# A change to a kernel

A Trainium2 kernel in Tile. Each change is traced through the code before it is run; then its result is given, and at the end why.

## The inputs

From the reference program:

~~~python
D_MODEL = 1024
BATCH = 1
SEQ = 256
DEPTH = 1
GRID_W = 64
CTX_LEN = 256
HEAD_DIM = 64
EPS = 1e-6
ATTN_HEADS = 8
ATTN_KV_HEADS = 2
ATTN_GROUP = ATTN_HEADS // ATTN_KV_HEADS
ATTN_WIDTH = ATTN_HEADS * HEAD_DIM
ATTN_KV_WIDTH = ATTN_KV_HEADS * HEAD_DIM
Q_BLOCK = 128
ROPE_THETA = 10000.0
HYENA_WIDTH = 256
HYENA_ORDER = 2
HYENA_SHORT = 3
HYENA_BANDS = 16
HYENA_POS_DIM = 1 + 2 * HYENA_BANDS
HYENA_FILTER_HIDDEN = 64
HYENA_DECAY_TARGET = 1e-2
HYENA_FAST_DECAY = 0.3
HYENA_SLOW_DECAY = 1.5
RWKV_HEADS = 4
RWKV_WIDTH = RWKV_HEADS * HEAD_DIM
RWKV_DECAY_RANK = 64
RWKV_ICLR_RANK = 64
RWKV_GATE_RANK = 128
RWKV_GN_EPS = 64e-5
RWKV_SPLITS = (RWKV_WIDTH, RWKV_WIDTH, RWKV_WIDTH, 2 * RWKV_DECAY_RANK, 2 * RWKV_ICLR_RANK, RWKV_GATE_RANK)
RWKV_PROJ = 3 * RWKV_WIDTH + 2 * RWKV_DECAY_RANK + 2 * RWKV_ICLR_RANK + RWKV_GATE_RANK
LRU_WIDTH = 256
LRU_BLOCKS = 4
LRU_BLOCK = LRU_WIDTH // LRU_BLOCKS
LRU_CONV = 4
LRU_C = 8.0
N_BRANCH = 4
N_GROUPS = 4
~~~

The reference program's inputs, by name, type and shape:

~~~text
x: float32 [1, 256, 1024]
c: float32 [1, 1024]
ctx: float32 [1, 256, 1024]
c_ctx: float32 [1024]
ada_w: float32 [1, 1024, 6144]
ada_b: float32 [1, 6144]
w_in: float32 [1, 1024, 7296]
q_norm: float32 [1, 64]
k_norm: float32 [1, 64]
hy_conv_w: float32 [1, 3, 768]
hy_conv_b: float32 [1, 768]
hy_f1: float32 [1, 33, 64]
hy_fb1: float32 [1, 64]
hy_f2: float32 [1, 64, 64]
hy_fb2: float32 [1, 64]
hy_f3: float32 [1, 64, 1024]
hy_skip: float32 [1, 2, 256]
rw_mu: float32 [1, 2, 1152]
rw_w0: float32 [1, 2, 256]
rw_w2: float32 [1, 2, 64, 256]
rw_a0: float32 [1, 2, 256]
rw_a2: float32 [1, 2, 64, 256]
rw_g2: float32 [1, 128, 256]
rw_k_k: float32 [1, 256]
rw_k_a: float32 [1, 256]
rw_r_k: float32 [1, 4, 64]
rw_ln_w: float32 [1, 256]
rw_ln_b: float32 [1, 256]
lru_conv_w: float32 [1, 4, 256]
lru_conv_b: float32 [1, 256]
lru_wa: float32 [1, 2, 4, 64, 64]
lru_ba: float32 [1, 2, 256]
lru_wx: float32 [1, 2, 4, 64, 64]
lru_bx: float32 [1, 2, 256]
lru_lambda: float32 [1, 2, 256]
w_br_attn: float32 [1, 512, 1024]
w_br_hyena: float32 [1, 256, 1024]
w_br_rwkv: float32 [1, 256, 1024]
w_br_lru: float32 [1, 256, 1024]
w_out: float32 [1, 1024, 1024]
moe_w_grp: float32 [1, 1024, 4]
moe_b_grp: float32 [1, 4]
moe_w_rt: float32 [1, 1024, 16]
moe_b_rt: float32 [1, 16]
moe_w1: float32 [1, 16, 1024, 512]
moe_w3: float32 [1, 16, 1024, 512]
moe_w2: float32 [1, 16, 512, 1024]
~~~

## The kernel

This version passes the check below. Parts that the changes do not touch are left out, as marked.

~~~python
import math
from contextlib import ExitStack
import numpy as np
import concourse.bass as bass
import concourse.tile as tile
from concourse import mybir
from concourse._compat import with_exitstack
F32 = mybir.dt.float32
F32R = mybir.dt.float32r
I32 = mybir.dt.int32
AF = mybir.ActivationFunctionType
ALU = mybir.AluOpType
AX = mybir.AxisListType
PSUM = bass.MemoryType.PSUM
D = 1024
S = 256
EPS = 1e-6
NE = 16
NSTAT = 2
RANK = [(1, 0, 128), (3, 0, 128), (5, 0, 96), (0, 0, 64), (0, 64, 64), (4, 0, 64), (4, 64, 64), (6, 0, 64),
        (6, 64, 64), (5, 96, 32), (2, 0, 32), (2, 32, 32), (2, 64, 32), (2, 96, 32)]
NGRP = NSTAT + 1 + max(g for g, _, _ in RANK)
assert len(RANK) == NE - NSTAT
NGRP += NGRP % 2
_PV = {}
def _pv_layout():
    off = 0
    for name, n in (
        ("c", 8), ("cc", 8), ("ada_b", 48), ("q_norm", 1), ("k_norm", 1),
        ("hcw", 18), ("hcb", 6), ("fb1", 1), ("fb2", 1), ("skip", 4),
        ("mu", 18), ("w0", 4), ("a0", 4), ("k_k", 2), ("k_a", 2), ("r_k", 2),
        ("ln_w", 2), ("ln_b", 2), ("lcw", 8), ("lcb", 2), ("lba", 4), ("lbx", 4), ("lam", 4),
    ):
        _PV[name] = (off, n)
        off += n
    return off
_NPV = _pv_layout()
def _cols(v):
    return np.ascontiguousarray(v.reshape(-1, 128).T)
def _pack_params(i):
    z = np.zeros(64, np.float32)
    parts = [
        _cols(i["c"]), _cols(i["c_ctx"]), _cols(i["ada_b"]),
        _cols(np.concatenate([i["q_norm"].ravel()] * 2)), _cols(np.concatenate([i["k_norm"].ravel()] * 2)),
        _cols(i["hy_conv_w"]), _cols(i["hy_conv_b"]),
        _cols(np.concatenate([z, i["hy_fb1"].ravel()])), _cols(np.concatenate([i["hy_fb2"].ravel(), z])),
        _cols(i["hy_skip"]), _cols(i["rw_mu"]), _cols(i["rw_w0"]), _cols(i["rw_a0"]),
        _cols(i["rw_k_k"]), _cols(i["rw_k_a"]), _cols(i["rw_r_k"]), _cols(i["rw_ln_w"]), _cols(i["rw_ln_b"]),
        _cols(i["lru_conv_w"]), _cols(i["lru_conv_b"]), _cols(i["lru_ba"]), _cols(i["lru_bx"]), _cols(i["lru_lambda"]),
    ]
    return np.ascontiguousarray(np.concatenate(parts, axis=1), dtype=np.float32)
_CN = {}
_CN_OFF = [0]
def _consts():
    outs = ([], [], [])
    def add(name, a, g=0):
        a = np.asarray(a, np.float32)
        if a.shape[0] < 128:
            a = np.concatenate([a, np.zeros((128 - a.shape[0],) + a.shape[1:], np.float32)])
        a = a.reshape(128, -1)
        _CN[name] = (sum(b.shape[1] for b in outs[g]), a.shape[1])
        outs[g].append(a)
    def add2(name, a):
        add(name, a, 1)
    def add3(name, a):
        add(name, a, 2)
# ... lines 67 to 75 left out
    _FEAT = np.ascontiguousarray(feat.T, dtype=np.float32)
# ... lines 77 to 110 left out
    tt = np.arange(64)
# ... lines 112 to 137 left out
_CONST, _CONSTH, _CONSTL = _consts()
T_Q, T_K, T_V, T_HY, T_R, T_RK, T_RV, T_W1, T_A1, T_G1, T_LG, T_LX, T_GT = (
    0, 4, 5, 6, 12, 14, 16, 18, 19, 20, 21, 23, 25)
def _tile_w_in(w):
    w = w.reshape(D, 7296)
    q = w[:, :512].reshape(D, 2, 4, 64).transpose(0, 2, 1, 3).reshape(D, 512)
    w = np.concatenate([q, w[:, 512:]], 1)
    return np.ascontiguousarray(w.reshape(8, 128, 57, 128).transpose(2, 1, 0, 3).reshape(57, 128, 1024))
def _tile_ada(w):
    return np.ascontiguousarray(w.reshape(8, 128, 12, 512).transpose(2, 1, 0, 3).reshape(12, 128, 4096))
def _blockdiag(i):
    out = np.zeros((128, 2, 2, 2, 128), np.float32)
    for a, name in enumerate(("lru_wa", "lru_wx")):
        w = i[name].reshape(2, 4, 64, 64)
        for d in range(2):
            for n in range(4):
                h = n % 2
                out[h * 64:h * 64 + 64, a, d, n // 2, h * 64:h * 64 + 64] = w[d, n]
    return out.reshape(128, 1024)
def _attn_rows(w):
    return np.ascontiguousarray(w.reshape(2, 4, 64, D).transpose(1, 0, 2, 3).reshape(512, D))
def _filter_pack(i):
    out = np.zeros((128, 1024), np.float32)
    out[:64] = i["hy_f3"].reshape(64, 1024)
    out[64:97, :256] = _FEAT
    out[64:97, 256:320] = i["hy_f1"].reshape(33, 64)
    out[64:128, 320:384] = i["hy_f2"].reshape(64, 64)
    return out
# ... lines 166 to 183 left out
class _Slots:
    def __init__(self, tc):
        self.tc = tc
        self.tag_of = {}
        self.last = {}
    def tile(self, pool, shape, dt, name, tag=None, bufs=1):
        tag = tag or name
        t = pool.tile(shape, dt, name=name, tag=tag, bufs=bufs)
        self.tag_of[t.tensor.name] = (pool.name, tag)
        return t
    def note(self, o, ins):
        n = getattr(getattr(o, "tensor", None), "name", None)
        key = self.tag_of.pop(n, None)
        if key is None:
            return
        if key in self.last:
            self.tc.add_manual_dep(ins.ins, self.last[key].ins.name, mybir.DependencyInfo(
                mybir.DependencyClass.NoSync, mybir.DependencyReason.SCHED_ONLY), reason="slots in order")
        self.last[key] = ins
class _Eng:
    def __init__(self, eng, slots):
        self._e, self._s = eng, slots
    def __getattr__(self, n):
        f = getattr(self._e, n)
        def g(*a, **k):
            r = f(*a, **k)
            self._s.note(k["out"] if "out" in k else a[0], r)
            if k.get("accum_out") is not None:
                self._s.note(k["accum_out"], r)
            return r
        return g
def body(ctx, tc, I, out, dbg=None, upto=None):
    nc = tc.nc
    P = 128
    dbg = dbg or {}
    slots = _Slots(tc)
    V, A, G, T, SP = (_Eng(e, slots) for e in (nc.vector, nc.scalar, nc.gpsimd, nc.tensor, nc.sync))
    mul, add, sub = ALU.mult, ALU.add, ALU.subtract
    def tap(name, ap):
        if name in dbg:
            nc.sync.dma_start(dbg[name], ap)
    def pool(name, stack, side="left", space=None):
        k = {"space": space} if space else {"side": side}
        return stack.enter_context(tc.tile_pool(name=name, bufs=1, **k))
    cp = pool("const", ctx)
    sy, sw, smix, sps = (ctx.enter_context(ExitStack()) for _ in range(4))
    keep = pool("keep", ctx)
    yp = pool("branches", sy)
    wp = pool("wstream", sw)
    mp = pool("mix", smix, side="right")
    ps = pool("psum", sps, space=PSUM)
    RAW, HI = 2, 3
    MA, MB = 7, 4
    B2, B4, O2, O4 = 13, 6, 6, 2
    def alloc(pool_, shape, tag, bufs, dt=F32):
        def f(name, dt=dt):
            return slots.tile(pool_, [P] + shape, dt, name, tag, bufs)
        return f
    b2, b4, b8 = alloc(mp, [512], "b2", B2), alloc(mp, [32, 32], "b4", B4), alloc(mp, [32, 64], "b8", 2)
    o2, o4 = alloc(mp, [512], "o2", O2), alloc(mp, [1024], "o4", O4)
    pj_, mm_, mo_ = alloc(ps, [512], "pj", 2), alloc(ps, [512], "mm", 4), alloc(ps, [512], "mo", 2)
    def pj():
        return pj_("pj")
    def mm():
        return mm_("mm")
    def mo():
        return mo_("mo")
    def act(o, i, f=AF.Copy, **k):
        A.activation(out=o, in_=i, func=f, **k)
    def stt(o, a, s, b, op0=mul, op1=add, eng=V):
        eng.scalar_tensor_tensor(out=o, in0=a, scalar=s, in1=b, op0=op0, op1=op1)
    def ts(o, a, s1, s2=None, op0=mul, op1=add, eng=V):
        if s2 is None:
            eng.tensor_scalar(out=o, in0=a, scalar1=s1, scalar2=None, op0=op0)
        else:
            eng.tensor_scalar(out=o, in0=a, scalar1=s1, scalar2=s2, op0=op0, op1=op1)
    def tt(o, a, b, op=mul, eng=V):
        eng.tensor_tensor(out=o, in0=a, in1=b, op=op)
    def cpy(o, i):
        V.tensor_copy(out=o, in_=i)
    def red(o, i, op=add):
        V.tensor_reduce(out=o, in_=i, axis=AX.X, op=op)
    def mmul(o, l, r, start=True, stop=True, shared=False):
        T.matmul(out=o, lhsT=l, rhs=r, start=start, stop=stop, skip_group_check=shared)
    def small(name, shape, bufs=1, p_=cp, dt=F32):
        return slots.tile(p_, [P] + shape, dt, name, name, bufs)
    NCA = 258
# ... lines 271 to 274 left out
    xin = slots.tile(mp, [P, 4, D], F32, "xin", "b16", 1)
    A.dma_start(xin[:, 0:2], I["ctx"].rearrange("(a p) d -> p a d", p=P))
    A.dma_start(xin[:, 2:4], I["x"].rearrange("(a p) d -> p a d", p=P))
    A.dma_start(cst[:, NCA:], I["cst"][:, NCA:])
    def pc(name):
        o, n = _PV[name]
        return pv[:, o:o + n]
    def cn(name):
        o, n = _CN[name]
        return cst[:, o:o + n]
    ident = cn("ident")
    def tr(o, i):
        T.transpose(out=o, in_=i, identity=ident[:i.shape[0], :i.shape[0]])
    def rsqrt(y, x, tag=""):
        t = small("rsq" + tag, [16], 1)[:, :x.free_size()]
        V.tensor_scalar(out=t.bitcast(I32), in0=x.bitcast(I32), scalar1=1, scalar2=None, op0=ALU.arith_shift_right)
        ts(y.bitcast(I32), t.bitcast(I32), -1.0, float(0x5f3759df))
        for _ in range(3):
            stt(t, y, -0.5, y, mul, mul)
            tt(t, t, x)
            stt(y, t, 1.5, y, add, mul)
    def head_rsqrt(sqs, scale, eps, n, psa, big, tag):
        na = n // 128
        nt = len(sqs)
        pn = psa()
        for i, sq in enumerate(sqs):
# ... lines 301 to 329 left out
    def rawt(more=False):
        if more and extra:
            return extra[0]("raw2")
        return slots.tile(wp, [P, 1024], F32, "raw", "raw", RAW)
# ... lines 334 to 350 left out
    def row(v):
        return rowB[v // 2][:, v % 2]
    def ada_rows():
        for q in range(2):
            rowB[q] = slots.tile(keep, [P, 2, D], F32, f"rowB{q}", f"h0{q}", 1)
# ... lines 356 to 371 left out
    def ada_step(n=1):
        for _ in range(n):
            next(rows_left, None)
# ... lines 375 to 386 left out
    hcx = [[slots.tile(wp if s_ else keep, [P, 8, 256], F32R, f"h{s_}{q}", f"h{s_}{q}", 1) for q in range(2)] for s_ in range(2)]
# ... lines 388 to 398 left out
    def split(w, hf):
        hi = slots.tile(wp, [P, 512], F32R, "whi", "whi", HI)
        lo = slots.tile(wp, [P, 512], F32R, "wlo", "wlo", HI)
        w = w[:, hf * 512:hf * 512 + 512]
        act(hi, w)
        cnt[0] += 1
        tt(lo, w, hi.bitcast(F32), sub, eng=G if cnt[0] % 3 else V)
        return hi, lo
    def proj(tile_i, both):
        w = rawt(True)
        SP.dma_start(w, I["w_in"][tile_i])
        p = pj()
        for hf in range(2):
            hi, lo = split(w, hf)
            for s_ in ((0, 1) if both else (1,)):
                o = p[:, s_ * 256:(s_ + 1) * 256] if both else p[:, 0:256]
                for jj in range(4):
                    j = 4 * hf + jj
                    ws = slice(jj * 128, (jj + 1) * 128)
                    mmul(o, hi[:, ws], hcx[s_][0][:, j], j == 0 and s_ == (0 if both else 1), False, both)
                    mmul(o, hi[:, ws], hcx[s_][1][:, j], False, False, both)
                    mmul(o, lo[:, ws], hcx[s_][0][:, j], False, j == 7, both)
        return p if both else p[:, 0:256]
# ... lines 422 to 425 left out
    def shift_mix(o, p, m, n):
        o3 = o.rearrange("p (n t) -> p n t", n=n)
        p3 = p.rearrange("p (n t) -> p n t", n=n)
        act(o, p, AF.Copy, scale=muc[:, m:m + 1])
        stt(o3[:, :, 1:], p3[:, :, :-1], mu[:, m:m + 1], o3[:, :, 1:])
        stt(o3[:, :, :-1], p3[:, :, 1:], mu[:, 9 + m:10 + m], o3[:, :, :-1])
    rwa = b2("rwa")
    rw2, ra2 = rwa[:, :256], rwa[:, 256:]
    rg2 = slots.tile(mp, [P, 256], F32, "rg2", "rg2", 1)
# ... lines 435 to 448 left out
    vT = [b2(f"vT{i}") for i in range(2)]
# ... lines 450 to 455 left out
    for i in range(2):
        act(kk[i], kT[i], AF.Copy, scale=pc("k_k")[:, i:i + 1])
        sq = b2("sq")
        act(sq, kk[i], AF.Square)
        sqs.append(sq)
    for i, pb in enumerate(head_rsqrt(sqs, 1.0, 1e-12, 512, mm, b8, "r")):
        tt(kk[i], pb, kk[i])
    rT = [slots.tile(mp, [P, 256], F32, f"rT{i}", f"rT{i}", 1) for i in range(2)]
    for i in range(2):
        shift_mix(rT[i], proj(T_R + i, False), i, 1)
    gs = slots.tile(mp, [P, 256], F32, "gs", "gs", 1)
    shift_mix(gs, proj(T_G1, False), 8, 1)
    act(gs, gs, AF.Tanh, scale=0.5)
    ts(gs, gs, 0.5, 0.5)
    fch = [slots.tile(mp, [P, 2, 8], F32, f"f{d}", f"f{d}", 1) for d in range(2)]
    kds = [slots.tile(mp, [P, 256], F32, f"kds{i}", f"kds{i}", 1) for i in range(2)]
    Xs = slots.tile(mp, [P, 32, 2, 64], F32, "Xs", "b16", 1)
    QX = b8("QX").rearrange("p (d h i c) s -> p d h i c s", d=2, i=2, h=2)
    AT1 = slots.tile(mp, [P, 16, 32], F32, "AT1", "at1", 1)
    KR = [[slots.tile(mp, [P, 768], F32, f"kr{d}{i}", "kr", 4) for i in range(2)] for d in range(2)]
    DN = [[None] * 2 for d in range(2)]
    def Kt(d, i, c8):
        o = c8 * 64 if c8 < 4 else 256 + (c8 - 4) * 128
        return KR[d][i][:, o:o + 64]
    def Rt(d, i, c8):
        o = 320 + (c8 - 4) * 128
        return KR[d][i][:, o:o + 64]
    def natural(src, name, big, psa, n=4):
        o = big(name).rearrange("p (a c) -> p a c", a=4)
        pb = psa()
        for a in range(n):
            tr(pb[:, a * 128:(a + 1) * 128], src[:, a * 128:(a + 1) * 128])
        act(o.rearrange("p a c -> p (a c)"), pb)
        return o
    Vn = [natural(vT[i], f"Vn{i}", b2, mm) for i in range(2)]
    vX = [slots.tile(mp, [P, 256], F32, f"vX{i}", f"vX{i}", 1) for i in range(2)]
    for i in range(2):
        cpy(vX[i], vT[i][:, 256:])
    ne = -math.exp(-0.5)
    def unit_keys(i, d):
        c = 2 * d + i
        pz = mm()
        mmul(pz, rw2[64 * d:64 * d + 64, i * 128:(i + 1) * 128], tw[64 * d:64 * d + 64, :])
        lw = b2(f"kt{d}{i}")
        act(lw, pz, AF.Tanh, scale=0.5, bias=hw0[:, c:c + 1])
        ts(lw, lw, 0.5 * ne, 0.5 * ne)
        L = b2("L")
        r_ = slice(None, None, -1) if d else slice(None)
        V.tensor_tensor_scan(out=L[:, r_], data0=cn("rm"), data1=lw[:, r_], initial=0.0, op0=mul, op1=add)
        e_ = 0 if d else 63
        Lc = L.rearrange("p (c t) -> p c t", t=64)
        f = fch[d][:, i]
        if d == 0:
            tt(f[:, 0:7], Lc[:, 0:7, e_], Lc[:, 1:8, e_], add)
            act(f[:, 0:7], f[:, 0:7], AF.Exp, scale=0.5)
        else:
            tt(f[:, 1:4], Lc[:, 1:4, e_], Lc[:, 0:3, e_], add)
            tt(f[:, 5:8], Lc[:, 5:8, e_], Lc[:, 4:7, e_], add)
            tt(f[:, 0:1], Lc[:, 0:1, e_], Lc[:, 7:8, e_], add)
            act(f[:, 0:4], f[:, 0:4], AF.Exp, scale=0.5)
            act(f[:, 5:8], f[:, 5:8], AF.Exp, scale=0.5)
        le = small("le", [8, 1], 2)
        ts(le, Lc[:, :, e_:e_ + 1], -0.5)
        tt(Lc, Lc, le.to_broadcast([P, 8, 64]), add)
        Lm = L
        E3 = b2("E3")
        act(E3, Lm, AF.Exp, scale=-1.0)
        KRx = KR[d][i][:, 256:].rearrange("p (c q t) -> p c q t", c=4, q=2)
        er = b2("er")[:, :256]
# ... lines 525 to 527 left out
        tt(lw, Lm, lw, sub, eng=G)
# ... lines 529 to 534 left out
        act(ta, pa, AF.Tanh, scale=0.5, bias=ha0[:, c:c + 1])
# ... lines 536 to 542 left out
        KN = b4("KN").rearrange("p a b -> p (a b)")
        KN4 = KN.rearrange("p (t q s) -> p t q s", t=4, q=4)
        four = lambda x: x.rearrange("p (t c s) -> p t c s", t=4, c=2)
        tt(KN4[:, :, 0::3], four(kd), four(E3))
        stt(ta, ta, 1.0, kk[i], add, mul)
        stt(KN4[:, :, 1:3], four(ta), -0.5, four(E3), mul, mul)
        return KN
    def unit_products(i, d, KN):
        for h in range(2):
            hs = slice(64 * h, 64 * h + 64)
            m = 16 * d + 8 * i + 4 * h
            pc_, px_, pt_ = mm(), mm(), mm() if d else None
            for c8 in range(8):
                c = c8 % 2
                vs, us = slice(64 * c, 64 * c + 64), slice(64 - 64 * c, 128 - 64 * c)
                kd_, nb_ = (KN[hs, (2 * c8 + q) * 64:(2 * c8 + q) * 64 + 64] for q in (c, 1 - c))
                Kc = Kt(d, i, c8)[hs]
                if c8 < 4:
                    o = slice(c8 * 64, c8 * 64 + 64)
                    mmul(pc_[vs, o], kd_, Kc)
                    mmul(pc_[us, o], *((Kc, nb_) if d else (nb_, Kc)))
                else:
                    k0 = 256 + (c8 - 4) * 128
                    o = slice((c8 - 4) * 128, (c8 - 4) * 128 + 128)
                    KRc = KR[d][i][hs, k0:k0 + 128]
                    mmul(px_[vs, o], kd_, KRc)
                    if d:
                        mmul(px_[us, o.start:o.start + 64], Kc, nb_)
                        mmul(px_[us, o.start + 64:o.stop], nb_, KRc[:, 64:])
                    else:
                        mmul(px_[us, o], nb_, KRc)
                if d:
                    mmul(pt_[us, (c8 // 2) * 32:(c8 // 2) * 32 + 32], nb_, Kc[:, :32])
            mk = cn(f"mask{d}").rearrange("p (c t) -> p c t", c=2).unsqueeze(1).to_broadcast([P, 2, 2, 64])
            p4 = px_.rearrange("p (t c q s) -> p t c q s", t=2, c=2, q=2)
            tt(Xs[:, m:m + 2], pc_[:, :256].rearrange("p (t c s) -> p t c s", t=2, c=2), mk)
            tt(Xs[:, m + 2:m + 4], p4[:, :, :, 0], mk)
            if d:
                tt(AT1[:, m - 16:m - 12], pt_[:, :128].rearrange("p (t s) -> p t s", t=4),
                   cn("late1").unsqueeze(1).to_broadcast([P, 4, 32]))
            tt(QX[:, d, h, i], px_.rearrange("p (c q s) -> p c q s", c=4, q=2)[:, :, 1],
               cn(f"inc{d}").unsqueeze(1).to_broadcast([P, 4, 64]))
        dn = DN[d][i] = b4("dn").rearrange("p a b -> p (a b)").rearrange("p (c k) -> p c k", c=8)
        for c2 in range(2):
            pb = mm()
            for c4 in range(4):
                o = (4 * c2 + c4) * 128
# ... lines 590 to 598 left out
    TT = b8("TT")
# ... lines 600 to 603 left out
        rows = slice(32 * q, 32 * q + 32)
# ... lines 605 to 612 left out
    VA, VB = b4("VA"), b4("VB")
# ... lines 614 to 639 left out
    for c in range(2):
        a0, b0 = 64 * c, 64 * c + 32
        act(TT[a0:a0 + 32, 0:16, 32:64], pO[a0:a0 + 32].rearrange("p (m t) -> p m t", m=16))
        cpy(TT[b0:b0 + 32, 16:32, 0:32], pO[b0:b0 + 32].rearrange("p (m t) -> p m t", m=16))
    order = [[0, 1, 2, 3, 4, 5, 6, 7], [3, 2, 1, 0, 7, 6, 5, 4]]
    Sts = [[slots.tile(mp, [P, 2, 128], F32, f"St{d}{k}", f"St{d}{k}", 1) for k in range(2)] for d in range(2)]
    for d in range(2):
        for k in range(2):
            G.memset(Sts[d][k], 0.0)
    py = mm().rearrange("p (i c s) -> p i c s", i=2, c=4)
    first = True
    for step in range(8):
        st = []
        for d in range(2):
            c8 = order[d][step]
            t_, c = c8 // 2, c8 % 2
            vs, us = slice(64 * c, 64 * c + 64), slice(64 - 64 * c, 128 - 64 * c)
            m0 = 16 * d + t_
            So = Sts[d][step % 2]
            VU = slots.tile(mp, [P, 2, 128], F32, f"VU{d}", f"VU{d}", 2)
            for i in range(2):
                G.tensor_copy(out=VU[vs, i], in_=Vn[i][vs, t_])
            pz = mm()
            for i in range(2):
                for h in range(2):
                    hs = slice(64 * h, 64 * h + 64)
                    mmul(pz[us, i * 128 + 64 * h:i * 128 + 64 * h + 64], Xs[vs, m0 + 8 * i + 4 * h, c, :],
                         Vn[i][vs, t_, hs], i + h == 0, not step, True)
            if step:
                for i in range(2):
                    mmul(pz[us, i * 128:i * 128 + 128], Kt(d, i, c8), So[:, i], False, True, True)
            zs = slots.tile(mp, [P, 2, 128], F32, f"zs{d}", f"zs{d}", 1)
            (act if d else cpy)(zs[us].rearrange("p i v -> p (i v)"), pz[us, :256])
            st.append((c8, c, vs, us, m0, So, VU, zs))
        for d, (c8, c, vs, us, m0, So, VU, zs) in enumerate(st):
            pu = mm()
            for i in range(2):
                for h in range(2):
                    hs = slice(64 * h, 64 * h + 64)
                    mmul(pu[us, i * 128 + 64 * h:i * 128 + 64 * h + 64], TT[us, m0 + 8 * i + 4 * h, :], zs[us, i, hs])
            (act if d else cpy)(VU[us].rearrange("p i v -> p (i v)"), pu[us, :256])
        for d, (c8, c, vs, us, m0, So, VU, zs) in enumerate(st):
            if step < 7:
                pS = mm()
                for i in range(2):
                    for h in range(2):
                        hs = slice(64 * h, 64 * h + 64)
                        mmul(pS[hs, i * 128 + 64 * h:i * 128 + 64 * h + 64], DN[d][i][:, c8, hs], VU[:, i, hs],
                             True, True, True)
                s1 = Sts[d][(step + 1) % 2]
                pS3 = pS[:, :256].rearrange("p (i v) -> p i v", i=2)
                for h in range(2):
                    hs = slice(64 * h, 64 * h + 64)
                    f_ = fch[d][hs, :, c8:c8 + 1].to_broadcast([64, 2, 64])
                    if step:
                        tt(s1[hs, :, hs], pS3[hs, :, hs], So[hs, :, hs], add)
                        tt(s1[hs, :, hs], s1[hs, :, hs], f_)
                    else:
                        tt(s1[hs, :, hs], pS3[hs, :, hs], f_)
            if c8 >= 4:
                for i in range(2):
                    o = py[:, i, c8 - 4, :]
                    mmul(o, So[:, i], Rt(d, i, c8), first, False, True)
                    first = False
                    for h in range(2):
                        hs = slice(64 * h, 64 * h + 64)
                        mmul(o[hs], VU[:, i, hs], QX[:, d, h, i, c8 - 4, :], False, True, True)
    ys = b2("ys")
    act(ys, py.rearrange("p i c s -> p (i c s)"))
    pm = mm()
    mmul(pm, cn("blk"), ys)
    stt(ys, pm, -1.0 / 64, ys)
    sq = b2("sq")
    act(sq, ys, AF.Square)
    rsb = head_rsqrt([sq], 1.0 / 64, 64e-5, 512, mm, b2, "r")[0]
    tt(ys, rsb, ys)
    rk = b2("rk")
# ... lines 717 to 721 left out
    yrw = slots.tile(yp, [P, 2, 256], F32, "yrw", "yrw", 1)
# ... lines 723 to 730 left out
    MAGIC = 12582912.0
# ... lines 732 to 737 left out
    dft3 = dft.rearrange("p (a f) -> p a f", a=2)
    def sine(o, p, b, rows):
        a_ = b2("sin")[rows]
        a, k = a_[:, :256], a_[:, 256:]
        ts(a, p, b, None, add)
        ts(k, a, 1.0 / (2 * math.pi), MAGIC)
        ts(k, k, MAGIC, None, sub)
        stt(a, k, -6.28125, a)
        stt(a, k, -(2 * math.pi - 6.28125), a)
        ts(a, a, 3.1415925, -3.1415925, ALU.min, ALU.max)
        act(o, a, AF.Sin)
# ... lines 749 to 797 left out
    act(l1, l1, AF.Exp, scale=-1.0)
# ... lines 799 to 814 left out
    ylr = slots.tile(yp, [P, 2, 256], F32, "ylr", "ylr", 1)
# ... lines 816 to 819 left out
        act(xc, p, AF.Identity, scale=lcw[:, 2 + i:3 + i], bias=pc("lcb")[:, i:i + 1])
# ... lines 821 to 861 left out
        act(g0, g0, AF.Tanh, scale=math.sqrt(2 / math.pi))
# ... lines 863 to 867 left out
    sq = o2("ksq")
    act(sq, kp, AF.Square)
    kf = o2("kf")
    act(kf, kp, AF.Copy, scale=pc("k_norm"))
    tt(kf, head_rsqrt([sq], 1.0 / 64, EPS, 512, mo, o4, "o")[0], kf)
    rot, rpc, rps = cn("rot"), cn("ropec"), cn("ropes")
    def rope(x):
        pr = mo()[:, :256]
        mmul(pr, rot, x)
        t = o2("rop")[:, :256]
        tt(t, pr, rps)
        tt(x, x, rpc, eng=G)
        tt(x, x, t, add, eng=G)
    rope(kf[:, 256:])
    vs = o2("vs")
    act(vs, proj(T_V, True))
    vn = natural(vs, "vn", o2, mo)
    idf = b4("idft").rearrange("p a b -> p (a b)")
    A.dma_start(idf, I["csth"][:, 1536:2560])
    idf = idf.rearrange("p (f t) -> p f t", f=4)
    z6 = [b2(f"z{q}").rearrange("p (i t) -> p i t", i=2) for q in range(3)]
    hcw = pc("hcw")
    for c in range(6):
        p = proj(T_HY + c, False)
        ada_step()
        z = z6[c // 2][:, c % 2]
        act(z, p, AF.Identity, scale=hcw[:, 6 + c:7 + c], bias=pc("hcb")[:, c:c + 1])
        stt(z[:, 1:], p[:, :-1], hcw[:, c:c + 1], z[:, 1:])
        stt(z[:, :-1], p[:, 1:], hcw[:, 12 + c:13 + c], z[:, :-1])
    yhy = slots.tile(yp, [P, 2, 256], F32, "yhy", "yhy", 1)
    y = z6[0]
    for o in range(2):
# ... lines 900 to 910 left out
        R_, I_ = (q.rearrange("p (f c) -> p f c", f=2) for q in (pR, pI))
# ... lines 912 to 915 left out
        s1, t1 = b2("s1").rearrange("p (f c) -> p f c", f=2), b2("t1").rearrange("p (f c) -> p f c", f=2)
# ... lines 917 to 921 left out
        tt(s0, s0, t0, sub, eng=G)
        tt(s1, s1, t1, add, eng=G)
# ... lines 924 to 929 left out
        for i in range(2):
            stt(yo[:, i], y[:, i], pc("skip")[:, 2 * o + i:2 * o + i + 1], pO[:, i * 256:i * 256 + 256])
        tt(yo, yo, z6[1 + o], eng=G)
        y = yo
    tap("hy", yhy)
    yat = slots.tile(yp, [P, 4, 256], F32, "yat", "yat", 1)
    for i in range(4):
        p = proj(T_Q + i, False)
        ada_step()
        qs = o2("qf")
        q_, sq = qs[:, :256], qs[:, 256:]
        act(sq, p, AF.Square)
        act(q_, p, AF.Copy, scale=pc("q_norm"))
        pq = mo()
        for a in range(2):
            mmul(pq[:, a * 2:a * 2 + 2], sq[:, a * 128:a * 128 + 128], cn("blk2"))
        rqx, rq = small("rqx", [4], 2), small("rq", [4], 2)
        ts(rqx, pq[:, :4], 1.0 / 64, EPS)
        rsqrt(rq, rqx, "o")
        ts(rq, rq, 0.125)
        rope(q_)
        pTs = []
        for h in range(2):
            hs = slice(64 * h, 64 * h + 64)
            pr_ = [o2("prob") for a in range(2)]
            st = small("sst", [2, 4], 3)
            for a in range(2):
                pz = mo()
                mmul(pz, q_[hs, a * 128:a * 128 + 128], kf[hs, :])
                red(st[:, a, 0:1], pz, ALU.max)
                r1 = rq[:, 2 * a + h:2 * a + h + 1]
                stt(st[:, a, 1:2], st[:, a, 0:1], -1.0, r1, mul, mul)
                act(pr_[a], pz, AF.Exp, scale=r1, bias=st[:, a, 1:2], accum_out=st[:, a, 2:3])
                V.reciprocal(out=st[:, a, 3:4], in_=st[:, a, 2:3])
                ts(pr_[a], pr_[a], st[:, a, 3:4], eng=G)
            pT = o4("pT").rearrange("p (k q) -> p k q", k=4)
            for k2 in range(2):
                pt = mo()
                for k_ in range(2):
                    for a in range(2):
# ... lines 970 to 987 left out
    x2 = slots.tile(post, [P, 2, D], F32, "x2", "x2", 1)
    A.dma_start(x2, I["x"].rearrange("(a p) d -> p a d", p=P))
    late = slots.tile(post, [P, _CONSTL.shape[1]], F32, "cstl", "cstl", 1)
    A.dma_start(late, I["cstl"])
    def cl(name):
        o, n = _CN[name]
        return late[:, o:o + n]
    mT = slots.tile(mg, [P, 8, 256], F32, "mT", "mT", 1)
    mh = ml = pw = None
    def w_out_part(j):
        cpy(mh[:, j], mT[:, j])
        tt(ml[:, j], mT[:, j], mh[:, j].bitcast(F32), sub)
        w = rawt()
        SP.dma_start(w, I["w_out"][j * 128:(j + 1) * 128, :])
        for hf in range(2):
            hi, lo = split(w, hf)
            for a in range(2):
                as_ = slice(a * 128, a * 128 + 128)
                o = pw[2 * a + hf]
                mmul(o, mh[:, j, as_], hi, j == 0, False)
                mmul(o, ml[:, j, as_], hi, False, False)
                mmul(o, mh[:, j, as_], lo, False, j == 7)
    k0 = {0: 0, 1: 4, 2: 6, 3: 8}
    for n_, (br, yb, nk) in enumerate(((3, ylr, 2), (2, yrw, 2), (0, yat, 4), (1, yhy, 2))):
        yh, yl, wh, wl = [], [], [], []
        for k2 in range(nk // 2):
            a = slots.tile(mg, [P, 512], F32R, "yh", "yh", 2)
            b = slots.tile(mg, [P, 512], F32R, "yl", "yl", 2)
# ... lines 1016 to 1029 left out
        for m in range(8):
            pg = proj(T_GT + 8 * br + m, False)
            ada_step()
            tg = slots.tile(mg, [P, 256], F32, "tg", "tg", 2)
# ... lines 1034 to 1040 left out
            if n_ == 0:
                stt(mT[:, m], tg, 1.0, pb, add, mul)
            else:
                stt(tg, tg, 1.0, pb, add, mul)
                tt(mT[:, m], mT[:, m], tg, add, eng=V if n_ == 3 else G)
            if n_ == 3:
                if m == 0:
                    mh, ml = (m8(n).rearrange("p (k c) -> p k c", k=8) for n in ("mh", "ml"))
                    pw = [mm() for _ in range(4)]
                w_out_part(m)
    ada_step(32)
    tap("mT", mT)
    for a in range(2):
        for hf in range(2):
            hs = slice(hf * 512, hf * 512 + 512)
            t = slots.tile(mg, [P, 512], F32, "xo", "xo", 2)
            stt(t, pw[2 * a + hf], 0.5, row(0)[:, hs], mul, mul)
            tt(x2[:, a, hs], x2[:, a, hs], t, add)
    tap("x2", x2)
# ... lines 1060 to 1063 left out
    p2 = pool("post2", ctx)
    ps2 = pool("psum2", ctx, space=PSUM)
    hb_, mb_ = alloc(ps2, [512], "hb", 4), alloc(ps2, [512], "mb", 4)
    def hb():
        return hb_("hb")
    def mb():
        return mb_("mb")
# ... lines 1071 to 1073 left out
    h2h, h2l = (slots.tile(p2, [P, 2, 8, 128], F32R, n, n, 1) for n in ("h2h", "h2l"))
# ... lines 1075 to 1079 left out
        for hf in range(2):
# ... lines 1081 to 1091 left out
        hv = h2[:, a].rearrange("p (c j) -> p j c", j=8)
# ... lines 1093 to 1108 left out
    def first_max(x, name):
        mx, e, oh = small(name + "m", [2, 1], 1, p2), small(name + "e", [2, 4], 1, p2), small(name + "o", [2, 4], 1, p2)
        red(mx, x, ALU.max)
        tt(e, x, mx.to_broadcast([P, 2, 4]), ALU.is_equal)
        stt(e, e, -16.0, io4, mul, add)
        ix = small(name + "i", [2, 1], 1, p2)
        red(ix, e, ALU.min)
        tt(oh, e, ix.to_broadcast([P, 2, 4]), ALU.is_equal)
        return mx, oh
# ... lines 1118 to 1176 left out
    lt_, slot = small("late", [2, 16], 1, p2), small("slot", [2, 16], 1, p2)
# ... lines 1178 to 1184 left out
    NP = NGRP // 2
# ... lines 1186 to 1197 left out
    def wtile():
        wn[0] += 1
        if wn[0] <= NSTAT * 6 and wn[0] > MA or (wn[0] > NSTAT * 6 and wn[0] % (MA + MB) >= MA):
            return slots.tile(moeB, [P, 2048], F32, "wB", "wB", MB)
        return slots.tile(moeA, [P, 2048], F32, "wA", "wA", MA)
    def wload(name, e, half):
        w = wtile()
        src = I[name]
        src = src[e] if isinstance(e, int) else src[bass.ds(e, 1)].rearrange("a d n -> (a d) n")
        j = src.shape[0] // 128
        src = src.rearrange("(p j) n -> p j n", j=j)
        jj = j // 2
        SP.dma_start(w.rearrange("p (j n) -> p j n", j=jj), src[:, half * jj:(half + 1) * jj])
        return w
# ... lines 1212 to 1216 left out
    def eid(e):
        if isinstance(e, int):
            return e
        if e not in regs:
            r = e[1]
            regs[e] = nc.values_load(eidi[0:1, r:r + 1], engines=[mybir.EngineType.SP], min_val=0, max_val=NE - 1,
                                     skip_runtime_bounds_check_because="sum over a one-hot of 16 experts")
        return regs[e]
    def subs(o, n):
        if n == 96:
            return [(o, 64), (o + 64, 32)]
        return [(o, n)]
    def gather(gp):
        Dh = slots.tile(p2, [P, 2, 256], F32R, "Dh", "Dh", 2)
        Dw = slots.tile(p2, [P, 2, 256], F32, "Dw", "Dw", 2)
        t = slots.tile(p2, [P, 2, 256], F32, "Dt", "Dt", 1)
# ... lines 1233 to 1250 left out
    def expert_group(g, gT, Dw):
# ... lines 1252 to 1265 left out
        rows = slice(0, used)
        a_ = slots.tile(p2, [P, 512], F32, "act", "act", 2)
# ... lines 1268 to 1272 left out
        aT = slots.tile(p2, [P, 4, 128], F32, "aT", "aT", 2)
# ... lines 1274 to 1277 left out
        cw = small("cw", [1], 2, p2)
        red(cw, pd[:, :256])
        DT = slots.tile(p2, [P, 256], F32R, "DT", "DT", 2)
        ts(DT, pd[:, :256], 0.0, None, ALU.is_gt)
        py_ = [mb() for _ in range(2)]
        ws = [[wload("w2", eid(e), half) for e, _, _ in groups[g]] for half in range(2)]
        for half in range(2):
            for jj in range(2):
                j = 2 * half + jj
                for hf in range(2):
                    for w, (e, o, n) in zip(ws[half], groups[g]):
                        for o_, n_ in subs(o, n):
                            mmul(py_[hf][o_:o_ + n_], aT[:, j, o_:o_ + n_],
                                 w[:, jj * 1024 + hf * 512:jj * 1024 + hf * 512 + 512], j == 0, j == 3)
        yh, yl = (slots.tile(p2, [P, 1024], F32R, n, n, 2) for n in ("yeh", "yel"))
        for hf in range(2):
            hs = slice(hf * 512, hf * 512 + 512)
            yw = slots.tile(p2, [P, 512], F32, "yw", "yw", 2)
            act(yw[rows], py_[hf][rows], AF.Copy, scale=cw[rows])
            cpy(yh[rows, hs], yw[rows])
            tt(yl[rows, hs], yw[rows], yh[rows, hs].bitcast(F32), sub, eng=G)
        return yh, yl, DT, rows
    def scatter(ys_):
        for a in range(2):
            as_ = slice(a * 128, a * 128 + 128)
            for hf in range(2):
                hs = slice(hf * 512, hf * 512 + 512)
                po = mb()
                n = len(ys_)
                for q, (yh, yl, DT, rows) in enumerate(ys_):
                    mmul(po, DT[rows, as_], yh[rows, hs], q == 0, False)
                    mmul(po, DT[rows, as_], yl[rows, hs], False, q == n - 1)
                t = slots.tile(p2, [P, 512], F32, "sct", "sct", 2)
                tt(t, po, row(3)[:, hs])
                tt(x2[:, a, hs], x2[:, a, hs], t, add, eng=G)
# ... lines 1313 to 1321 left out
    with tc.If(over > 0):
# ... lines 1323 to 1329 left out
        for a in range(2):
            hs_ = slots.tile(p2, [P, 8, 128], F32, "yeh", "yeh", 2)
# ... lines 1332 to 1337 left out
        for e in range(NE):
            w13 = [[wload(name, e, half) for half in range(2)] for name in ("w1", "w3")]
            w2_ = [wload("w2", e, half) for half in range(2)]
            for a in range(2):
# ... lines 1342 to 1348 left out
                a_ = slots.tile(p2, [P, 512], F32, "act", "act", 2)
# ... lines 1350 to 1354 left out
                aT = slots.tile(p2, [P, 4, 128], F32, "aT", "aT", 2)
                act(aT.rearrange("p j s -> p (j s)"), pt)
                for hf in range(2):
# ... lines 1358 to 1362 left out
                    t = slots.tile(p2, [P, 512], F32, "sct", "sct", 2)
# ... lines 1364 to 1368 left out
def tile_hybrid_mixers_moe(ctx: ExitStack, tc: tile.TileContext, inputs, out):
    body(ctx, tc, inputs, out)
def kernel(**inputs):
# ... lines 1372 to 1376 left out
    for name, a in prepare(inputs).items():
        a = np.ascontiguousarray(a)
        arrays[f"in_{name}_dram"] = a
        aps[name] = nc.dram_tensor(f"in_{name}_dram", a.shape, mybir.dt.from_np(a.dtype), kind="ExternalInput").ap()
    out = nc.dram_tensor("out_0_dram", (S, D), F32, kind="ExternalOutput").ap()
# ... lines 1382 to 1386 left out
~~~

## The check

Each version is built for the chip and then run in the instruction-level simulator with its race detector on. The run must end, and the outputs must be finite and agree with the reference within bounds. A version can fail by a data race, a semaphore race, a deadlock, NaN or inf, wrong values, a read of memory that it has not written, or a refusal by the build. The simulator fills memory that was never written with NaN and refuses most reads of bytes that still belong to an earlier tile. Tile gives a tile its slot at its first write; tiles of one tag take their slots in the order in which the code first writes them, while other ready work may be reordered; a deadlock over slots is found when the kernel is built. The race detector takes semaphore waits and drains, with what follows from them, as order. Queue order serves between TensorE's matmuls and transposes, except in the row-tile case below; on another engine it does not order a compute instruction's write after an earlier compute instruction's read, whatever the distance. It also counts as data races, when nothing orders them, two engines on one PSUM bank and 32-partition quadrant, reads included; two matmuls from different row tiles of one tiling mode into one bank and quadrant; and two Pool instructions in which different Q7 cores both read or both write the same 16 partitions, the cores being counted from each operand's start partition. A wait on an engine's compute instruction covers its earlier compute instructions. Most reads of SBUF or PSUM bytes last written under another tensor's name are refused, padding included.

## Change 1, to the kernel above

~~~diff
--- before.py
+++ after.py
@@ -234,14 +234,14 @@
     ps = pool("psum", sps, space=PSUM)
     RAW, HI = 2, 3
     MA, MB = 7, 4
-    B2, B4, O2, O4 = 13, 6, 6, 2
+    B2, B4, O2, O4 = 11, 7, 6, 2
     def alloc(pool_, shape, tag, bufs, dt=F32):
         def f(name, dt=dt):
             return slots.tile(pool_, [P] + shape, dt, name, tag, bufs)
         return f
     b2, b4, b8 = alloc(mp, [512], "b2", B2), alloc(mp, [32, 32], "b4", B4), alloc(mp, [32, 64], "b8", 2)
     o2, o4 = alloc(mp, [512], "o2", O2), alloc(mp, [1024], "o4", O4)
-    pj_, mm_, mo_ = alloc(ps, [512], "pj", 2), alloc(ps, [512], "mm", 4), alloc(ps, [512], "mo", 2)
+    pj_, mm_, mo_ = alloc(ps, [512], "pj", 2), alloc(ps, [512], "mm", 3), alloc(ps, [512], "mo", 3)
     def pj():
         return pj_("pj")
     def mm():
@@ -467,7 +467,7 @@
     shift_mix(gs, proj(T_G1, False), 8, 1)
     act(gs, gs, AF.Tanh, scale=0.5)
     ts(gs, gs, 0.5, 0.5)
-    fch = [slots.tile(mp, [P, 2, 8], F32, f"f{d}", f"f{d}", 1) for d in range(2)]
+    fch = small("fch", [2, 2, 8])
     kds = [slots.tile(mp, [P, 256], F32, f"kds{i}", f"kds{i}", 1) for i in range(2)]
     Xs = slots.tile(mp, [P, 32, 2, 64], F32, "Xs", "b16", 1)
     QX = b8("QX").rearrange("p (d h i c) s -> p d h i c s", d=2, i=2, h=2)
@@ -487,7 +487,12 @@
             tr(pb[:, a * 128:(a + 1) * 128], src[:, a * 128:(a + 1) * 128])
         act(o.rearrange("p a c -> p (a c)"), pb)
         return o
-    Vn = [natural(vT[i], f"Vn{i}", b2, mm) for i in range(2)]
+    Vn = b4("Vn").rearrange("p a b -> p (a b)").rearrange("p (t i c) -> p t i c", t=4, i=2)
+    for i in range(2):
+        pb = mm()
+        for a in range(4):
+            tr(pb[:, a * 128:(a + 1) * 128], vT[i][:, a * 128:(a + 1) * 128])
+        act(Vn[:, :, i], pb.rearrange("p (a c) -> p a c", a=4))
     vX = [slots.tile(mp, [P, 256], F32, f"vX{i}", f"vX{i}", 1) for i in range(2)]
     for i in range(2):
         cpy(vX[i], vT[i][:, 256:])
@@ -504,16 +509,14 @@
         V.tensor_tensor_scan(out=L[:, r_], data0=cn("rm"), data1=lw[:, r_], initial=0.0, op0=mul, op1=add)
         e_ = 0 if d else 63
         Lc = L.rearrange("p (c t) -> p c t", t=64)
-        f = fch[d][:, i]
+        f = fch[:, d, i]
         if d == 0:
             tt(f[:, 0:7], Lc[:, 0:7, e_], Lc[:, 1:8, e_], add)
-            act(f[:, 0:7], f[:, 0:7], AF.Exp, scale=0.5)
         else:
-            tt(f[:, 1:4], Lc[:, 1:4, e_], Lc[:, 0:3, e_], add)
-            tt(f[:, 5:8], Lc[:, 5:8, e_], Lc[:, 4:7, e_], add)
-            tt(f[:, 0:1], Lc[:, 0:1, e_], Lc[:, 7:8, e_], add)
-            act(f[:, 0:4], f[:, 0:4], AF.Exp, scale=0.5)
-            act(f[:, 5:8], f[:, 5:8], AF.Exp, scale=0.5)
+            tt(f[:, 0:3], Lc[:, 3:0:-1, e_], Lc[:, 2::-1, e_], add)
+            tt(f[:, 3:4], Lc[:, 0:1, e_], Lc[:, 7:8, e_], add)
+            tt(f[:, 4:7], Lc[:, 7:4:-1, e_], Lc[:, 6:3:-1, e_], add)
+        act(f[:, 0:7], f[:, 0:7], AF.Exp, scale=0.5)
         le = small("le", [8, 1], 2)
         ts(le, Lc[:, :, e_:e_ + 1], -0.5)
         tt(Lc, Lc, le.to_broadcast([P, 8, 64]), add)
@@ -551,7 +554,7 @@
         for h in range(2):
             hs = slice(64 * h, 64 * h + 64)
             m = 16 * d + 8 * i + 4 * h
-            pc_, px_, pt_ = mm(), mm(), mm() if d else None
+            pc_, px_ = mm(), mm()
             for c8 in range(8):
                 c = c8 % 2
                 vs, us = slice(64 * c, 64 * c + 64), slice(64 - 64 * c, 128 - 64 * c)
@@ -572,13 +575,13 @@
                     else:
                         mmul(px_[us, o], nb_, KRc)
                 if d:
-                    mmul(pt_[us, (c8 // 2) * 32:(c8 // 2) * 32 + 32], nb_, Kc[:, :32])
+                    mmul(pc_[us, 256 + (c8 // 2) * 32:288 + (c8 // 2) * 32], nb_, Kc[:, :32])
             mk = cn(f"mask{d}").rearrange("p (c t) -> p c t", c=2).unsqueeze(1).to_broadcast([P, 2, 2, 64])
             p4 = px_.rearrange("p (t c q s) -> p t c q s", t=2, c=2, q=2)
             tt(Xs[:, m:m + 2], pc_[:, :256].rearrange("p (t c s) -> p t c s", t=2, c=2), mk)
             tt(Xs[:, m + 2:m + 4], p4[:, :, :, 0], mk)
             if d:
-                tt(AT1[:, m - 16:m - 12], pt_[:, :128].rearrange("p (t s) -> p t s", t=4),
+                tt(AT1[:, m - 16:m - 12], pc_[:, 256:384].rearrange("p (t s) -> p t s", t=4),
                    cn("late1").unsqueeze(1).to_broadcast([P, 4, 32]))
             tt(QX[:, d, h, i], px_.rearrange("p (c q s) -> p c q s", c=4, q=2)[:, :, 1],
                cn(f"inc{d}").unsqueeze(1).to_broadcast([P, 4, 64]))
@@ -642,68 +645,62 @@
         act(TT[a0:a0 + 32, 0:16, 32:64], pO[a0:a0 + 32].rearrange("p (m t) -> p m t", m=16))
         cpy(TT[b0:b0 + 32, 16:32, 0:32], pO[b0:b0 + 32].rearrange("p (m t) -> p m t", m=16))
     order = [[0, 1, 2, 3, 4, 5, 6, 7], [3, 2, 1, 0, 7, 6, 5, 4]]
-    Sts = [[slots.tile(mp, [P, 2, 128], F32, f"St{d}{k}", f"St{d}{k}", 1) for k in range(2)] for d in range(2)]
-    for d in range(2):
-        for k in range(2):
-            G.memset(Sts[d][k], 0.0)
+    Sts = [slots.tile(mp, [P, 2, 2, 128], F32, f"St{k}", f"St{k}", 1) for k in range(2)]
+    for k in range(2):
+        G.memset(Sts[k], 0.0)
     py = mm().rearrange("p (i c s) -> p i c s", i=2, c=4)
     first = True
+    hv = [slice(0, 64), slice(64, 128)]
     for step in range(8):
+        So, Sn = Sts[step % 2], Sts[(step + 1) % 2]
         st = []
         for d in range(2):
             c8 = order[d][step]
-            t_, c = c8 // 2, c8 % 2
-            vs, us = slice(64 * c, 64 * c + 64), slice(64 - 64 * c, 128 - 64 * c)
-            m0 = 16 * d + t_
-            So = Sts[d][step % 2]
+            c = c8 % 2
             VU = slots.tile(mp, [P, 2, 128], F32, f"VU{d}", f"VU{d}", 2)
-            for i in range(2):
-                G.tensor_copy(out=VU[vs, i], in_=Vn[i][vs, t_])
-            pz = mm()
+            G.tensor_copy(out=VU[hv[c]], in_=Vn[hv[c], c8 // 2])
+            st.append((c8, c8 // 2, hv[c], hv[1 - c], 16 * d + c8 // 2, VU))
+        pz = mm()
+        for d, (c8, t_, vs, us, m0, VU) in enumerate(st):
             for i in range(2):
                 for h in range(2):
-                    hs = slice(64 * h, 64 * h + 64)
-                    mmul(pz[us, i * 128 + 64 * h:i * 128 + 64 * h + 64], Xs[vs, m0 + 8 * i + 4 * h, c, :],
-                         Vn[i][vs, t_, hs], i + h == 0, not step, True)
-            if step:
+                    mmul(pz[us, i * 128 + 64 * h:i * 128 + 64 * h + 64], Xs[vs, m0 + 8 * i + 4 * h, c8 % 2, :],
+                         Vn[vs, t_, i, hv[h]], i + h == 0, not step, True)
+        if step:
+            for d, (c8, t_, vs, us, m0, VU) in enumerate(st):
                 for i in range(2):
-                    mmul(pz[us, i * 128:i * 128 + 128], Kt(d, i, c8), So[:, i], False, True, True)
-            zs = slots.tile(mp, [P, 2, 128], F32, f"zs{d}", f"zs{d}", 1)
-            (act if d else cpy)(zs[us].rearrange("p i v -> p (i v)"), pz[us, :256])
-            st.append((c8, c, vs, us, m0, So, VU, zs))
-        for d, (c8, c, vs, us, m0, So, VU, zs) in enumerate(st):
-            pu = mm()
+                    mmul(pz[us, i * 128:i * 128 + 128], Kt(d, i, c8), So[:, d, i], False, True, True)
+        zs = slots.tile(mp, [P, 2, 128], F32, "zs", "zs", 2)
+        cpy(zs.rearrange("p i v -> p (i v)"), pz[:, :256])
+        pu = mm()
+        for d, (c8, t_, vs, us, m0, VU) in enumerate(st):
             for i in range(2):
                 for h in range(2):
-                    hs = slice(64 * h, 64 * h + 64)
-                    mmul(pu[us, i * 128 + 64 * h:i * 128 + 64 * h + 64], TT[us, m0 + 8 * i + 4 * h, :], zs[us, i, hs])
+                    mmul(pu[us, i * 128 + 64 * h:i * 128 + 64 * h + 64], TT[us, m0 + 8 * i + 4 * h, :], zs[us, i, hv[h]])
+        for d, (c8, t_, vs, us, m0, VU) in enumerate(st):
             (act if d else cpy)(VU[us].rearrange("p i v -> p (i v)"), pu[us, :256])
-        for d, (c8, c, vs, us, m0, So, VU, zs) in enumerate(st):
-            if step < 7:
-                pS = mm()
+        if step < 7:
+            pS = mm().rearrange("p (d i v) -> p d i v", d=2, i=2)
+            for d, (c8, t_, vs, us, m0, VU) in enumerate(st):
                 for i in range(2):
                     for h in range(2):
-                        hs = slice(64 * h, 64 * h + 64)
-                        mmul(pS[hs, i * 128 + 64 * h:i * 128 + 64 * h + 64], DN[d][i][:, c8, hs], VU[:, i, hs],
-                             True, True, True)
-                s1 = Sts[d][(step + 1) % 2]
-                pS3 = pS[:, :256].rearrange("p (i v) -> p i v", i=2)
-                for h in range(2):
-                    hs = slice(64 * h, 64 * h + 64)
-                    f_ = fch[d][hs, :, c8:c8 + 1].to_broadcast([64, 2, 64])
-                    if step:
-                        tt(s1[hs, :, hs], pS3[hs, :, hs], So[hs, :, hs], add)
-                        tt(s1[hs, :, hs], s1[hs, :, hs], f_)
-                    else:
-                        tt(s1[hs, :, hs], pS3[hs, :, hs], f_)
-            if c8 >= 4:
+                        mmul(pS[hv[h], d, i, hv[h]], DN[d][i][:, c8, hv[h]], VU[:, i, hv[h]], True, True, True)
+            for h in range(2):
+                f_ = fch[hv[h], :, :, step:step + 1].to_broadcast([64, 2, 2, 64])
+                o = Sn[hv[h], :, :, hv[h]]
+                if step:
+                    tt(o, pS[hv[h], :, :, hv[h]], So[hv[h], :, :, hv[h]], add)
+                    tt(o, o, f_)
+                else:
+                    tt(o, pS[hv[h], :, :, hv[h]], f_)
+        if step >= 4:
+            for d, (c8, t_, vs, us, m0, VU) in enumerate(st):
                 for i in range(2):
                     o = py[:, i, c8 - 4, :]
-                    mmul(o, So[:, i], Rt(d, i, c8), first, False, True)
+                    mmul(o, So[:, d, i], Rt(d, i, c8), first, False, True)
                     first = False
                     for h in range(2):
-                        hs = slice(64 * h, 64 * h + 64)
-                        mmul(o[hs], VU[:, i, hs], QX[:, d, h, i, c8 - 4, :], False, True, True)
+                        mmul(o[hv[h]], VU[:, i, hv[h]], QX[:, d, h, i, c8 - 4, :], False, True, True)
     ys = b2("ys")
     act(ys, py.rearrange("p i c s -> p (i c s)"))
     pm = mm()
@@ -882,6 +879,20 @@
     vs = o2("vs")
     act(vs, proj(T_V, True))
     vn = natural(vs, "vn", o2, mo)
+    yat = slots.tile(yp, [P, 4, 256], F32, "yat", "yat", 1)
+    rqx, rq = small("rqx", [4, 4]), small("rq", [4, 4])
+    for i in range(4):
+        p = proj(T_Q + i, False)
+        sq, q_ = o2("qsq")[:, :256], yat[:, i]
+        act(sq, p, AF.Square)
+        act(q_, p, AF.Copy, scale=pc("q_norm"))
+        pq = mo()
+        for a in range(2):
+            mmul(pq[:, a * 2:a * 2 + 2], sq[:, a * 128:a * 128 + 128], cn("blk2"))
+        ts(rqx[:, i], pq[:, :4], 1.0 / 64, EPS)
+        rope(q_)
+    rsqrt(rq.rearrange("p i k -> p (i k)"), rqx.rearrange("p i k -> p (i k)"), "o")
+    ts(rq, rq, 0.125)
     idf = b4("idft").rearrange("p a b -> p (a b)")
     A.dma_start(idf, I["csth"][:, 1536:2560])
     idf = idf.rearrange("p (f t) -> p f t", f=4)
@@ -932,22 +943,9 @@
         tt(yo, yo, z6[1 + o], eng=G)
         y = yo
     tap("hy", yhy)
-    yat = slots.tile(yp, [P, 4, 256], F32, "yat", "yat", 1)
     for i in range(4):
-        p = proj(T_Q + i, False)
         ada_step()
-        qs = o2("qf")
-        q_, sq = qs[:, :256], qs[:, 256:]
-        act(sq, p, AF.Square)
-        act(q_, p, AF.Copy, scale=pc("q_norm"))
-        pq = mo()
-        for a in range(2):
-            mmul(pq[:, a * 2:a * 2 + 2], sq[:, a * 128:a * 128 + 128], cn("blk2"))
-        rqx, rq = small("rqx", [4], 2), small("rq", [4], 2)
-        ts(rqx, pq[:, :4], 1.0 / 64, EPS)
-        rsqrt(rq, rqx, "o")
-        ts(rq, rq, 0.125)
-        rope(q_)
+        q_ = yat[:, i]
         pTs = []
         for h in range(2):
             hs = slice(64 * h, 64 * h + 64)
@@ -957,7 +955,7 @@
                 pz = mo()
                 mmul(pz, q_[hs, a * 128:a * 128 + 128], kf[hs, :])
                 red(st[:, a, 0:1], pz, ALU.max)
-                r1 = rq[:, 2 * a + h:2 * a + h + 1]
+                r1 = rq[:, i, 2 * a + h:2 * a + h + 1]
                 stt(st[:, a, 1:2], st[:, a, 0:1], -1.0, r1, mul, mul)
                 act(pr_[a], pz, AF.Exp, scale=r1, bias=st[:, a, 1:2], accum_out=st[:, a, 2:3])
                 V.reciprocal(out=st[:, a, 3:4], in_=st[:, a, 2:3])
@@ -1046,7 +1044,7 @@
             if n_ == 3:
                 if m == 0:
                     mh, ml = (m8(n).rearrange("p (k c) -> p k c", k=8) for n in ("mh", "ml"))
-                    pw = [mm() for _ in range(4)]
+                    pw = [mm(), mm(), mm(), mo()]
                 w_out_part(m)
     ada_step(32)
     tap("mT", mT)
@@ -1292,10 +1290,8 @@
         yh, yl = (slots.tile(p2, [P, 1024], F32R, n, n, 2) for n in ("yeh", "yel"))
         for hf in range(2):
             hs = slice(hf * 512, hf * 512 + 512)
-            yw = slots.tile(p2, [P, 512], F32, "yw", "yw", 2)
-            act(yw[rows], py_[hf][rows], AF.Copy, scale=cw[rows])
-            cpy(yh[rows, hs], yw[rows])
-            tt(yl[rows, hs], yw[rows], yh[rows, hs].bitcast(F32), sub, eng=G)
+            act(yh[rows, hs], py_[hf][rows], AF.Copy, scale=cw[rows])
+            stt(yl[rows, hs], py_[hf][rows], cw[rows], yh[rows, hs].bitcast(F32), mul, sub)
         return yh, yl, DT, rows
     def scatter(ys_):
         for a in range(2):
~~~

### Trace

1. The diff, hunk by hunk.
- Pools: `b2` 13→11, `b4` 6→7; PSUM `mm` 4→3, `mo` 2→3.
- `fch`: one tile `[P,2,2,8]` in `cp`.
- `Vn`: one `b4` tile `[P,4,2,128]`, filled from `mm` tiles.
- `unit_keys`: `f` indexed by step; reversed slices for d=1.
- `unit_products`: `pt_` folded into `pc_` columns 256:384.
- Recurrence: `Sts` merged over d; one `pz`, `pu`, `pS`, `zs` per step serves both directions.
- Q projection, `rope` and `rsqrt` hoisted; q stored in `yat`; `rq` becomes `[4,4]`.
- `pw` = three `mm` and one `mo`.
- `expert_group`: `yw` removed; ACT writes `yh`, DVE `stt` writes `yl` from PSUM.

2. Space. PSUM: 2+3+3 = 8 banks, equal to the earlier 2+4+2. `mix`: `b2` drops 2×2048 B, `b4` gains 4096 B. `Sts` is 2×2048 B against 4×1024 B. `zs` is 2×1024 B in both versions. `fch` moves 128 B to `cp`. Growth is small.

3. `fch` for d=1. `order[1]` = 3,2,1,0,7,6,5,4. Old: f[c]=L[c]+L[c-1] for c=1..3 and 5..7, f[0]=L0+L7. New: `Lc[:, 3:0:-1]` = 3,2,1 with `Lc[:, 2::-1]` = 2,1,0 gives steps 0..2 (L3+L2, L2+L1, L1+L0). `f[:, 3:4]` = L0+L7 is step 3. `7:4:-1` with `6:3:-1` gives steps 4..6. Column 7 is never written; the read `fch[..., step:step + 1]` sits under `if step < 7`, so it stops at column 6.

4. `Vn`. Layout (t, i, c); `act(Vn[:, :, i], pb...)` writes `[P,4,128]` for each i, so all 1024 columns are written before the loop. `Vn[hv[c], c8 // 2]` is `[64,2,128]`, the shape of `VU[hv[c]]`. Source and destination start on the same partition.

5. `pc_` columns 256:384. `(c8 // 2) * 32` runs 0..96, so the last write ends at 384, inside the bank. Every matmul is `start=True, stop=True`, so cleared bits leave the data intact. Both `us` halves get each column block (c8 even and odd). Operands `nb_` and `Kc` start at `hs` for all matmuls into `pc_`, so one row tile writes the bank. `mm` need falls to two tiles.

6. `mm` slots in the recurrence. `py` holds one of three from its first write at step 4. `pz`, `pu`, `pS` rotate through the rest: `pz` frees after `cpy(zs...)`, `pu` after the two `VU` copies, `pS` after the `tt` lines. Each wait is on earlier code, so this loop has no cycle. Lines 600–639, which may hold several `mm` tiles at once, are left out, as are the peak users of `b2`.

7. Partition halves per step. Step 0: d0 c8=0, c=0, `vs`=0:64, `us`=64:128; d1 c8=3, c=1, `vs`=64:128, `us`=0:64. Step 3: c8=3 and 0. Step 4: c8=4 and 7. Step 7: c8=7 and 4. Parities are always opposite, so the two directions write disjoint quadrants of `pz` and `pu`, and `cpy(zs, pz[:, :256])` reads only written bytes.

8. `pz` accumulation bits. `i + h == 0` starts each direction on its own two quadrants; d1's start clears only quadrants 0–1 at step 0. The later column blocks overwrite on clear bits and the `Kt` matmuls add. Values match the old code.

9. Row tiles in `pz`: can two row tiles meet in one bank and quadrant? Step 0: d0's matmuls read `Xs[vs]`, `Vn[vs]` at rows 0:64 and write partitions 64:128. d1's read rows 64:128 and write partitions 0:64. The row tiles differ, the bank is the same, the quadrants differ. The check names as a race two matmuls from different row tiles "into one bank and quadrant", which this pair is not. The Trainium skill's page "PSUM — Partial Sum Buffer" quotes the vendor as forbidding different row tiles in one bank at once, but its measured collision is per bank × quadrant, so a residual risk stays if the detector were coarser than stated. The `Kt` matmuls have K=128, M=64, another tiling mode, so queue order serves against the 64×64 ones.

10. `pu`. `TT[us]`, `zs[us]` and `pu[us]` share `us`: tiles (64,64) and (0,0) at even steps, again disjoint quadrants. `cpy` reads d0's half and `act` reads d1's half: two engines, one bank, different quadrants, and Tile serialises same-bank pairs of two engines within a tensor. `VU[vs]` comes from Pool and `VU[us]` from these copies, so `VU` is whole before `pS`.

11. `pS` and `py`. `pS[hv[h], d, i, hv[h]]` uses K=128, a single row tile, with columns d*256+i*128+64h, ending at 512. The `tt` reads exactly those blocks. Only one input is in PSUM. `o` has three free dims (d, i, 64); `f_` is `[64,2,2,64]` on the same partitions as `o`. Off-diagonal blocks of `Sts` stay at the `G.memset` zero. `step >= 4` equals `c8 >= 4` for both orders. `first` starts `py` once over all 128 partitions; the py matmul order (d, i, h) is unchanged.

12. Pool neighbours. The two `G.tensor_copy` of a step use opposite halves, each operand counted from its own start partition. Counted that way, both use cores 0–3 on different partitions. d0 at step 0 reads `Vn[0:64, 0]` and d1 at step 1 reads `Vn[0:64, 1]` from the same start, so the same cores serve the same partitions. Between these copies no core mismatch arises.

13. Hoisted q. `yat[:, i]` is written by `act(q_, p, ...)` before `rope` reads it. `rqx[:, i]` is written for all four i before `rsqrt`; `x.free_size()` = 16 fits the `[16]` scratch. `rq[:, i, 2 * a + h...]` matches. `o2` live here: `kf`, `vn`, `qsq`, `rop`, at most `vs` as well, within 6. In attention, the `q_` reads for both h precede the collection of `pTs`; the write of the result into `yat` is left out (970–987), and Tile orders it after reads traced earlier. The `ada_step()` count is unchanged.

14. `pw`. Three `mm` and one `mo` are first written at n_=3, m=0. The source of `pb` is left out; it had to coexist with four held `mm`, and `mo` keeps two free slots, as many as the pool had before.

15. `expert_group`. ACT writes F32R, as `act(hi, w)` does in `split`. `stt` computes `py_*cw − yh`, with one PSUM tensor input, an SBUF pointer scalar and `rows` starting at 0. DVE reads `yh`, so it waits on the ACT read of the same bank. The Trainium skill does not say whether `stt` with an F32R output is refused.

16. Weighing. No printed line yields a certain fault. The riskiest new access is the pair of row tiles into shared `pz`/`pu`, closed by `order` giving opposite parity, so `hv[1 - c]` differs per direction. Next come slot shortage with `mm`=3 or `b2`=11 in unseen lines (deadlock) and a build refusal of an operand form. The forecast is a pass.

Verdict before the run: it passes the check (chance of passing: 60 in 100).

### Result

The version passed the check.

## Why change 1 passed

A near version deadlocked:

~~~text
DeadlockException: Deadlock detected!
Tile mm_4907 (needed by I-4929, InstMatmult from kernel.py::209) is waiting for a slot of tag 'mm' (without tag= or offset=, a tile's tag is its name) of pool 'psum' (bufs=3); all of that tag's slots are held by mm_4904, mm_4905, mm_4906.
Tile raw2_5282 (needed by I-5283, InstDMACopy from kernel.py::209) is waiting for a slot of tag 'raw2' (without tag= or offset=, a tile's tag is its name) of pool 'merge' (bufs=3); all of that tag's slots are held by raw2_5072, raw2_5142, raw2_5212.
[cut]
~~~

From that version to this one:

~~~diff
--- before.py
+++ after.py
@@ -1045,5 +1045,5 @@
                 if m == 0:
                     mh, ml = (m8(n).rearrange("p (k c) -> p k c", k=8) for n in ("mh", "ml"))
-                    pw = [mm() for _ in range(4)]
+                    pw = [mm(), mm(), mm(), mo()]
                 w_out_part(m)
     ada_step(32)
~~~

The tightest place is the output projection. The change cuts the tag `mm` to three slots with `alloc(ps, [512], "mm", 3)`, while `w_out_part` keeps four accumulators open: `o = pw[2 * a + hf]` is started at `j == 0`, stopped at `j == 7`, and read only afterwards by `stt(t, pw[2 * a + hf], 0.5, row(0)[:, hs], mul, mul)`. All four must hold a slot at once.

The rule comes from the message and the code: a tile waits for a slot of its tag until a holder is released, and here no holder is released before that last read. With `pw = [mm() for _ in range(4)]` the near version asks for four of three: mm_4907, needed by I-4929, waits on mm_4904, mm_4905 and mm_4906, the other three `pw` tiles: the four numbers are consecutive, as that list allocates them, and `pw[3]` is the last of the four that `w_out_part` writes. Their release needs `j == 7`, which needs `whi` and `wlo` slots, and these come to be held by weights that the stalled `pw[3]` matmuls still have to read. The wait of raw2_5282 is likely downstream, since weights in the held `raw2` tiles cannot be consumed. That deadlock is found at build, so no program results.

The original kernel has the same line and was protected by `"mm", 4`. Here `pw = [mm(), mm(), mm(), mo()]` takes three `mm` slots and one of the three `mo` slots, leaving two; 2+3+3 = 8 banks. The simulator pass settles nothing about the chip (not run).

The trace in hindsight. Step 14 decided it: three `mm` and one `mo`, with two `mo` slots left. It rested on the left-out source of `pb`, and step 16 ranked slot shortage second and placed it only "in unseen lines", though the printed `pw` line was the one the near version broke on. Steps 6, 13 and 15 also rested on left-out lines or an unknown. The pass settles, for the check only, `mm`=3 and `b2`=11 in the unseen code, the two row tiles on different quadrants of `pz` and `pu` (steps 9–10), and the F32R output of `stt`. The vendor's bank-wide wording on row tiles, cited in step 9, stays open for the chip.

To carry over. When a change lowers `bufs` of a tag, find every place that holds several tiles of that tag until a later read, such as a list of open accumulators, and count them against the new number.
